# A change to a kernel

A Trainium2 kernel in raw Bass. Each change is traced through the code before it is run; then its result is given, and at the end why.

## The inputs

From the reference program:

~~~python
D_MODEL = 1024
BATCH = 1
SEQ = 256
DEPTH = 1
N_META = 16
ATTN_HEADS = 4
ATTN_HEAD_DIM = 64
ATTN_VALUE_DIM = 2 * ATTN_HEAD_DIM
ATTN_WIDTH = ATTN_HEADS * ATTN_VALUE_DIM
CONV_WIDTH = D_MODEL - ATTN_WIDTH
CONV_K = 3
MIX_WIDTH = ATTN_WIDTH + CONV_WIDTH
IN_PROJ_WIDTH = 3 * ATTN_WIDTH + 3 * CONV_WIDTH
N_EXPERTS = 16
EC_CAPACITY_FACTOR = 2
D_FF_EXPERT = 2 * D_MODEL
ROPE_THETA = 10000.0
Q_BLOCK = 128
NORM_EPS = 1e-6
N_BRANCHES = 4
BRANCH_WIDTH = 512
D_FF = 4 * D_MODEL
DN_HEADS = 4
DN_HEAD_DIM = 128
DN_CONV = 4
DN_CHUNK = 64
MLA_HEADS = 4
MLA_Q_RANK = 256
MLA_KV_RANK = 128
MLA_NOPE = 128
MLA_ROPE = 64
MLA_V = 128
MLA_QK_DIM = MLA_NOPE + MLA_ROPE
SG_GROUPS = 4
SG_GROUP_DIM = 128
SG_CHUNK = 128
FOX_HEADS = 4
FOX_HEAD_DIM = 128
D_IN = sum(IN_SPLITS)
_drawn_inputs = setup_inputs
def setup_inputs(seed=0):
    out = dict(first_inputs(seed))
    for name, value in second_inputs(seed + 1).items():
        if name != "x":
            out[name + "_2"] = value
    return out
def setup_inputs(seed=0):
    import zlib
    import numpy as np
    out = dict(_drawn_inputs(seed))
    spreads = {}
    factors = {'lambda_q1': 8.0,
     'attn_subln_g': 3.729,
     'ffn_norm_g': 3.964,
     'mla_q_norm_g_2': 6.351,
     'mla_kv_norm_g_2': 3.432,
     'mla_qk_q_g_2': 6.075,
     'mla_qk_k_g_2': 6.016,
     'fox_q_norm_g_2': 4.181,
     'fox_k_norm_g_2': 4.613,
     'dn_out_norm_g_2': 3.466,
     'sg_v_norm_g_2': 4.938,
     'sg_b_s_2': 3.411}
    for name, (base, spread) in spreads.items():
        noise = np.random.default_rng([zlib.crc32(name.encode()), seed]).standard_normal(out[name].shape)
        drawn = base * np.exp(spread * noise) if base else spread * noise
        out[name] = __import__('jax').numpy.asarray(drawn.astype(out[name].dtype))
    for name, factor in factors.items():
        out[name] = (out[name] * factor).astype(out[name].dtype)
    return out
~~~

## The kernel

This version passes the check below. Parts that the changes do not touch are left out, as marked.

~~~python
from contextlib import ExitStack
from itertools import cycle
import numpy as np
import concourse.bass as bass
from concourse import mybir
F32 = mybir.dt.float32
F32R = mybir.dt.float32r
I32 = mybir.dt.int32
ALU = mybir.AluOpType
ACT = mybir.ActivationFunctionType
AX = mybir.AxisListType.X
P = 128
D = 1024
L = 272
NM = 16
NE = 16
CAP = 34
EPS = 1e-6
TT = [(16, 128), (144, 128), (0, 16)]
C_ID, C_ONE, C_ROT, C_COS, C_SIN, C_IOTA = 0, 128, 256, 384, 656, 928
NCST = 992
K_TRIC, K_TRI, K_ONE, K_BLK, K_SEL, K_LEV, K_MB, K_INV = 0, 128, 256, 384, 512, 768, 1536, 1792
NK2 = 1824
W_N1, W_CONV, W_DT, W_ALOG, W_OUTG, W_QN, W_KVN, W_QG, W_KG = 0, 8, 56, 60, 64, 65, 67, 68, 260
W_SGB, W_FQ, W_FK, W_FB, W_N2, W_SGG = 452, 456, 457, 458, 462, 470
NW2 = 982
TWO_PI = 6.283185307179586
C1 = 6.28125
C2 = float(np.float32(0.0019350051879882812))
C3 = TWO_PI - C1 - C2
V_MIXG, V_CONV, V_SUB, V_LAM, V_WR = 0, 8, 20, 21, 277
V_N2 = 405
NVEC = 413
RING = 20
# ... lines 35 to 40 stand in the diff
P_QKV, P_NAT, P_GATE, P_BRANCH, P_OUT, P_FF1, P_FF2, P_END = 0, 12, 40, 72, 88, 96, 128, 160
BPOS = (0, 1, 3, 2)
PASSES = ((0, 0), (0, 1), (1, 0))
UNITS = [(fox, h, ti) for fox in (True, False) for h in range(4) for ti in range(2)]
def constants():
    c = np.zeros((P, NCST), np.float32)
    c[:, C_ID:C_ID + 128] = np.eye(P)
    c[:, C_ONE:C_ONE + 128] = 1.0
    for m in range(P):
        if m % 64 < 32:
            c[m + 32, C_ROT + m] = -1.0
        else:
            c[m - 32, C_ROT + m] = 1.0
    inv = (np.float32(10000.0) ** (-np.arange(0, 64, 2, dtype=np.float32) / np.float32(64))).astype(np.float32)
    ang = np.arange(L, dtype=np.float32)[:, None] * inv[None, :]
    c[:, C_COS:C_COS + L] = np.tile(np.cos(ang).T, (4, 1))
    c[:, C_SIN:C_SIN + L] = np.tile(np.sin(ang).T, (4, 1))
    c[:, C_IOTA:C_IOTA + 64] = np.arange(64)[None, :]
    return c
def constants_2():
    k = np.zeros((P, NK2), np.float32)
    j, i = np.arange(P)[:, None], np.arange(P)[None, :]
    k[:, K_TRIC:K_TRIC + 128] = (j <= i) & (j // 64 == i // 64)
    k[:, K_TRI:K_TRI + 128] = j <= i
    k[:, K_ONE:K_ONE + 128] = 1.0
    k[:, K_BLK:K_BLK + 128] = j // 64 == i // 64
    k[:64, K_SEL:K_SEL + 128] = 1.0
    k[64:, K_SEL + 128:K_SEL + 256] = 1.0
    for n in range(6):
        s = 1 << n
        k[:, K_LEV + 128 * n:K_LEV + 128 * n + 128] = (i // s % 2 == 1) & (j // s == i // s - 1)
    k[:, K_MB + 128:K_MB + 256] = np.where(i <= j, 0.0, -1e30)
    k[:, K_INV:K_INV + 32] = (np.float32(10000.0) ** (-np.arange(0, 64, 2, dtype=np.float32) / np.float32(64)))[None, :]
    return k
class Signals:
# ... lines 76 to 84 left out
    def mark(self, name, *event, by=1):
        self.count[name] = self.count.get(name, 0) + by
        if not self.final:
            assert event not in self.value, event
        self.value[event] = (name, self.count[name])
        return self.sem(name), by
    def at(self, *event):
        if not self.final:
            return None, 0
        name, n = self.value[event]
        return self.sem(name), n
# ... lines 96 to 100 left out
    def wait_ge(self, sem, value):
        if sem is not None and self.reached.get(sem.name, 0) < value:
            self.e.wait_ge(sem, value)
            self.reached[sem.name] = value
class Rehearsal:
    def then_inc(self, sem, by):
        return self
# ... lines 108 to 112 left out
    def wait_ge(self, sem, value):
        return self
# ... lines 115 to 120 left out
        before, self.held[bank] = self.held.get(bank), tile
# ... lines 122 to 125 left out
def bc(ap, axis, n):
    a = ap.unsqueeze(axis)
    shape = list(a.shape)
    shape[axis] = n
    return a.broadcast_to(shape)
class Memory:
    def __init__(self, nc):
        base = -(-nc.sbuf_base // 64) * 64
        nc_top = 57048
        def sb(name, col, cols, dt=F32):
            return nc.alloc_sbuf_tensor_at("sb_" + name, [P, cols], dt, offset=base + 4 * col)[:, :]
        self.cst = cst = sb("cst", 0, NCST)
        self.vec = vec = sb("vec", 992, 416)
        self.gbc = sb("gbc", 1408, 1024)
        hx = 2432
        self.H = sb("H", hx, 3072).rearrange("p (t d) -> p t d", t=3)
        self.sm = sb("sm", 5504, 768)
        self.posi = sb("posi", 6272, 8, I32)[:, 0:2]
        tab = sb("tab", 6280, 128)
        self.invf = sb("invf", 6408, 32)
        self.cosN = tab[:, 0:64].rearrange("p (t c) -> p t c", t=2)
        self.sinN = tab[:, 64:128].rearrange("p (t c) -> p t c", t=2)
        self.ident = cst[:, C_ID:C_ID + 128]
        self.ones = cst[:, C_ONE:C_ONE + 128]
        self.cosT = cst[:, C_COS:C_COS + L]
        self.sinT = cst[:, C_SIN:C_SIN + L]
        self.rotm = cst[:, C_ROT:C_ROT + 128]
        self.iota = cst[:, C_IOTA:C_IOTA + 64]
        self.wr = vec[:, V_WR:V_WR + 128].rearrange("p (k c) -> p k c", k=8)
        cells = [0]
        def small(n):
            cells[0] += n
            assert cells[0] <= 768
            return self.sm[:, cells[0] - n:cells[0]]
        def small2(n):
            return small(2 * n).rearrange("p (t c) -> p t c", t=2)
        self.ss, self.rs, self.mhalf = small(4), small(4), small(16)
        self.posf = small(2)
        self.ang, self.kk, self.rr = small(64), small(64), small(64)
        self.lt, self.l2, self.l3, self.lam = small(128), small(2), small(2), small(2)
        self.st = small(16)
        self.oss, self.osr = small(12), small(12)
        self.rt, self.m8 = small(12), small(8)
        self.fr = small(16)
        self.spx, self.spa = small2(8), small2(8)
        self.g8, self.lf, self.beta = small2(4), small2(4), small2(4)
        self.ea = small(4)
        self.GC, self.eg, self.ed, self.egl, self.bg = small(40), small(8), small(8), small(16), small(8)
        self.n8 = [small(8), small(8)]
        self.c4 = {key: small(4) for key in [(name, ti) for name in ("fq", "fk", "sg", "q", "k", "on") for ti in range(2)]}
# ... lines 176 to 182 stand in the diff
            at[0] += -(-n // 8) * 8
            if len(dims) == 1:
                v = v.rearrange("p (a b) -> p a b", a=dims[0])
            elif len(dims) == 2:
                v = v.rearrange("p (a b c) -> p a b c", a=dims[0], b=dims[1])
            return v
        at[0] = ring0 + 2048 * (WH_SLOT + 2)
        self.kT = take("kT", 4 * L, 4)
        self.qT = take("qT", 4 * L, 4)
        self.Am, self.AT = take("Am", 2 * L, 2), take("AT", 2 * 3 * 128, 2, 3)
        self.cv = take("cv", 2 * L, 2)
        self.Pm, self.up = take("Pm", 4 * L, 2, 2), take("up", 2 * (L + 2), 2)
        self.Osq = take("Osq", 512)
        self.O = take("O", 3 * 512, 3)
        mix0 = at[0]
        self.mixT = take("mixT", 8 * L, 8)
        hnlo = sb("hnlo", at[0], 8 * L, F32R).rearrange("p (a b) -> p a b", a=8)
        ar0 = ring0 + 2048 * RING
        assert at[0] + 8 * L <= ar0
        at[0] = mix0
        self.qraw, self.t1, self.t2 = take("qraw", 2 * L, 2), take("t1", 2 * L, 2), take("t2", 2 * L, 2)
        at[0] = ar0
        self.XN = take("XN", 3072, 3)
        self.V = sb("V", ar0, 3 * 512).rearrange("p (a b) -> p a b", a=3)
        self.hnT = take("hnT", 8 * L, 8)
        junk0 = at[0]
        self.junk = take("junk", 1024)
        self.hnp = [sb("hnhi", at[0], 8 * L, F32R).rearrange("p (a b) -> p a b", a=8), hnlo]
        at[0] += 8 * L
        self.cxs = take("cxs", L)
        self.ring_lo = [sb(f"ringlo{s}", ring0 + 2048 * s, 2048, F32R) for s in range(IN_SLOTS)]
        self.wh = [sb(f"wh{j}", ring0 + 2048 * WH_SLOT + 1024 * j, 1024, F32R) for j in range(4)] + [sb("wh4", junk0, 1024, F32R)]
        self.aT = self.gbc[:, 0:L + 6]
        self.wk = self.gbc[:, 280:280 + 2 * (L + 6)].rearrange("p (a b) -> p a b", a=2)
        at[0] = ar0
        self.XG = take("XG", 8 * 576, 8)
        self.S = sb("S", at[0], 2 * NE * CAP, F32R).rearrange("p (a b c) -> p a b c", a=2, b=NE)
        at[0] += 2 * NE * CAP
        self.GA, self.GT = take("GA", 256, 2), take("GT", 256, 2)
        at[0] = ar0 + 6272
# ... lines 223 to 228 left out
        hi = sb("XNhi", xn0, 2048, F32R).rearrange("p (t c) -> p t c", t=2)
        lo = [sb("XNlo0", xn0 + 2048, 1024, F32R), sb("XNlo1", hx + 2048, 1024, F32R)]
        self.XNp = [[hi[:, ti, :] for ti in range(2)], lo]
        at[0] = ring0
        hr = sb("hr", at[0], 4096, F32R).rearrange("p (q c) -> p q c", q=2)
# ... lines 234 to 236 left out
        late0 = at[0] = ring0 + 4096
# ... lines 238 to 241 left out
        assert raw0 == ring0 + 2048 * RAW_SLOT
        self.raw = [sb(f"raw{r}", raw0 + 1024 * r, 1024) for r in range(RAW)]
        at[0] = raw0 + 1024 * RAW
        KW = take("KW", NK2 + NW2)
        self.KW, self.KT, self.VW = KW, KW[:, 0:NK2], KW[:, NK2:NK2 + NW2]
        at[0] = ring0 + 2048 * WP_SLOT
        wp = sb("wp", at[0], WR * 2048, F32R).rearrange("p (w q c) -> p w q c", w=WR, q=2)
# ... lines 249 to 260 left out
        self.PT = sb("PT", hx + 2048, 512).rearrange("p (t c) -> p t c", t=2)
        self.CT1 = sb("CT1", hx + 2560, 512).rearrange("p (t c) -> p t c", t=2)
# ... lines 263 to 290 left out
        self.MK = self.KB
        self.MR = NN[:, 2560:3072].rearrange("p (t h d) -> p t h d", t=2, h=4)
        self.MV = self.KG
        self.Q1, self.Q2 = heads(Ff[:, 0:1024]), heads(Ff[:, 1024:2048])
        self.K1, self.K2 = heads(SUV[:, 0:1024]), heads(SUV[:, 1024:2048])
        self.rope_w = [RT[:, 128 * i:128 * i + 128].rearrange("p (h d) -> p h d", h=4) for i in range(4)]
        self.ST, self.SD, self.VN = heads(R4[:, 0:512]), heads(R4[:, 512:1024]), heads(R4[:, 2048:2560])
        self.ON = R1[:, 2048:3072].rearrange("p (t h d) -> p t h d", t=2, h=4)
        self.DM = self.Z.rearrange("p t c -> p (t c)").rearrange("p (j t c) -> p j t c", j=2, t=2)
        self.MB = self.KT[:, K_MB:K_MB + 256]
        self.R0 = R4[:, 0:256]
        self.SCs = [KDT[:, 256 * j:256 * j + 256] for j in range(4)]
        self.PTs = [self.SC[:, 0, :], self.SC[:, 1, :], self.PT[:, 0, :], self.PT[:, 1, :]]
        self.MT = NN[:, 0:2048].rearrange("p (m c) -> p m c", m=8)
        self.TM = self.SC
        at[0] = big0
        fh = sb("fh", at[0], 16384, F32R).rearrange("p (q m c) -> p q m c", q=2, m=32)
        self.fh = [fh[:, q] for q in range(2)]
        late = sb("late", late0, 7168)
        self.XB2 = late[:, 0:2048].rearrange("p (t c) -> p t c", t=2)
        self.tmp2 = [late[:, 2048:3072], late[:, 6144:7168]]
        self.RL = late[:, 3072:7168].rearrange("p (j q c) -> p j q c", j=8, q=2)
        assert late0 + 7168 <= raw0 and big0 + 16384 <= nc_top
    def first_piece(self, j):
        i = j // 2 if j < 8 else 6 + (j - 8) // 2
        c = slice(128 * (j % 2), 128 * (j % 2) + 128)
        w, hi, lo = (v.rearrange("p (k c) -> p k c", k=8) for v in (self.ring[i], self.wh[j % 5], self.ring_lo[i]))
        return w[:, :, c], hi, lo[:, :, c]
    def BT(self, i):
        return self.BTf[:, 1024 * BPOS[i]:1024 * BPOS[i] + 1024].rearrange("p (h c) -> p h c", h=4)
    def gate_room(self, i, m):
        at = (0, 2048, 2048, 0)[i] + m * 256
        return (self.R1 if i < 2 else self.R4)[:, at:at + 256]
def ring_slot(i):
# ... lines 325 to 330 stand in the diff
def raw_turn(n):
    return n if n <= 48 else n + 2 if n == 49 else n + 3
RAW_UQ, RAW_UKV = 49, 52
def pe_program(pe, m, sig, banks):
    e, at, mark = pe.e, sig.at, sig.mark
    PS, ident = m.PS, m.ident
    def room(bank, *tile):
        before = banks.put(bank, *tile)
        if before is not None:
            pe.wait_ge(*at("out", *before))
        return bank
    pe.wait_ge(*at("ident"))
    for ti, (c0, n) in enumerate(TT):
        for half in range(2):
            b = room(2 * ti + half, "hnT1", ti, half)
            pe.wait_ge(*at("xn1", ti))
            for k in range(4):
                c = half * 4 + k
                ins = e.transpose(PS[:, b, k * 128:k * 128 + n], m.XN[0:n, ti, c * 128:c * 128 + 128], ident[0:n, 0:n])
            ins.then_inc(*mark("pe_turn", "in", "hnT1", ti, half))
    def first(j):
        pe.wait_ge(*at("first hi", j))
        pe.wait_ge(*at("first lo", j))
        return m.first_piece(j)[1:]
    def proj(tile, bank, j):
        b = room(bank, *tile)
        hi = m.first_piece(j)[1]
        pe.wait_ge(*at("first hi", j))
        for k in range(8):
            e.matmul(PS[:, b, 0:L], hi[:, k, :], m.hnp[0][:, k, :], start=(k == 0), stop=False)
        hi, lo = first(j)
        for k in range(8):
            e.matmul(PS[:, b, 0:L], lo[:, k, :], m.hnp[0][:, k, :], start=False, stop=False)
        for ti in range(3):
# ... lines 365 to 381 left out
    for ti, (c0, n) in enumerate(TT):
        b = room((6, 7, 6)[ti], "V", ti)
        if ti < 2:
            for k in range(8):
                pe.wait_ge(*at("w", 4 + k // 4))
                ins = e.matmul(PS[0:n, b, :], m.hnT[:, k, c0:c0 + n], m.ring[4 + k // 4][:, (k % 4) * 512:(k % 4) * 512 + 512],
                               start=(k == 0), stop=(k == 7))
        else:
            for k in range(2):
                for g in range(4):
                    o = (2 * (g % 2) + k) * 512
                    ins = e.matmul(PS[32 * g:32 * g + n, b, :], m.hnT[:, 2 * g + k, c0:c0 + n],
                                   m.ring[4 + g // 2][:, o:o + 512], start=(k == 0), stop=(k == 1), tile_position=(0, 32 * g))
# ... lines 395 to 446 left out
    def out_tile(ti, db, bank):
# ... lines 448 to 452 left out
        for c in range(8):
            pe.wait_ge(*at("w", 12 + c // 2))
            w = m.ring[ring_slot(12 + c // 2)]
# ... lines 456 to 473 left out
    for c in range(4):
        for g in range(4):
            ch, db = 4 * (g % 2) + c, g // 2
            w = m.ring[ring_slot(12 + ch // 2)]
# ... lines 478 to 493 left out
    logits(0, 4)
    logits(2, 5)
    turn_normed(1, 2, 3)
    logits(1, 6)
    b = room(7, "affT")
    for ti, (c0, n) in enumerate(TT):
        pe.wait_ge(*at("aff", ti))
        ins = e.transpose(PS[0:16, b, c0:c0 + n], m.af[0:n, ti, :], ident[0:n, 0:n])
    ins.then_inc(*mark("pe_out", "in", "affT"))
    b = room(7, "ranksT")
    pe.wait_ge(*at("ranks"))
    for ti, (c0, n) in enumerate(TT[:2]):
        ins = e.transpose(PS[0:n, b, ti * 16:ti * 16 + 16], m.aT[0:16, c0:c0 + n], ident[0:16, 0:16])
    ins.then_inc(*mark("pe_out", "in", "ranksT"))
    misc = cycle((5, 6, 7))
    def gather(c):
        for half in range(2):
            b = room((4, 6)[c % 2] + half, "xg", c, half)
            for ti in range(2):
                pe.wait_ge(*at("xn hi", ti))
                pe.wait_ge(*at("xn lo", ti))
                pe.wait_ge(*at("slots", half, ti))
                for q in range(2):
                    ins = e.matmul(PS[:, b, 0:272], m.XNp[q][ti][:, c * 128:c * 128 + 128], m.S[:, ti, 8 * half:8 * half + 8, :],
                                   start=(ti == 0 and q == 0), stop=(ti == 1 and q == 1))
            ins.then_inc(*mark("pe_moe", "in", "xg", c, half))
    def gate_up(ex):
        r0 = CAP * ex
        for k in range(8):
            if ex == 0:
                if k < 7:
                    gather(k + 1)
                pe.wait_ge(*at("xg pad"))
                pe.wait_ge(*at("out", "xg", k, 0))
                pe.wait_ge(*at("out", "xg", k, 1))
# ... lines 529 to 535 stand in the diff
                        ins = e.matmul(PS[64 * g:64 * g + 64, b, :], m.XG[:, k, r0:r0 + 64],
                                       m.ring[s][:, (2 * g + q) * 512:(2 * g + q) * 512 + 512], start=(k == 0), stop=(k == 7))
                ins.then_inc(*mark("pe_moe", "used", slot))
    def gates(p):
        b = room(next(misc), "gt", p)
        for ti in range(2):
            pe.wait_ge(*at("gated", p, ti))
            ins = e.transpose(PS[:, b, ti * 128:ti * 128 + 128], m.GA[:, ti, :], ident)
        ins.then_inc(*mark("pe_moe", "in", "gt", p))
    def scatter(p):
        pe.wait_ge(*at("out", "gt", p))
        pe.wait_ge(*at("out", "y", 2 * p + 1))
        for ti in range(2):
            for db in range(2):
                b = room(next(misc), "sc", p, ti, db)
                e.matmul(PS[:, b, :], m.GT[:, ti, :], m.Y[:, db * 512:db * 512 + 512], start=True, stop=True).then_inc(*mark("pe_moe", "in", "sc", p, ti, db))
    def turn_hidden(ex):
        for q in range(2):
            b = room(next(misc), "ht", ex, q)
            pe.wait_ge(*at("out", "gu", ex, q, 1))
            for i in range(4):
                ins = e.transpose(PS[:, b, i * 128:i * 128 + 128], m.SL[:, q, i * 128:i * 128 + 128], ident)
            ins.then_inc(*mark("pe_moe", "in", "ht", ex, q))
    def down(ex):
        b = room(4, "y", ex)
        pe.wait_ge(*at("out", "ht", ex, 0))
        pe.wait_ge(*at("out", "ht", ex, 1))
# ... lines 563 to 569 stand in the diff
                    ins = e.matmul(PS[64 * g:64 * g + 64, b, :], m.HT[:, c % 8, (c // 8) * 64:(c // 8) * 64 + 64],
                                   m.ring[s][:, a * 1024 + g * 512:a * 1024 + g * 512 + 512], start=(c == 0), stop=(c == 15))
            ins.then_inc(*mark("pe_moe", "used", slot))
    gather(0)
    for ex in range(NE):
        gate_up(ex)
        if ex % 2 == 0:
            if ex >= 2:
                scatter(ex // 2 - 1)
            gates(ex // 2)
        turn_hidden(ex)
        down(ex)
    scatter(NE // 2 - 1)
    rot = cycle(range(6))
    def turn_two(src, name):
        for ti in range(2):
            for half in range(2):
                b = room(next(rot), name, ti, half)
                pe.wait_ge(*at(name, ti))
                for k in range(4):
                    c = half * 4 + k
                    ins = e.transpose(PS[:, b, k * 128:k * 128 + 128], src[:, ti, c * 128:c * 128 + 128], ident)
                ins.then_inc(*mark("pe_norm", "in", name, ti, half))
    def normed(name):
        for ti in range(2):
            for half in range(2):
                pe.wait_ge(*at(name + " hi", ti, half))
                pe.wait_ge(*at(name + " lo", ti, half))
    def piece(n):
        pe.wait_ge(*at("hi", n))
        pe.wait_ge(*at("lo", n))
        return m.wp_hi[n % WR], m.wp_lo[n % WR]
    def tile3(b, K, lhs, rhs):
        for k in range(K):
            for q, (p1, p2) in enumerate(PASSES):
# ... lines 605 to 639 left out
    def turn4(srcs, after, *tile, rows=128):
        b = room(next(rot), *tile)
        for event in after:
            pe.wait_ge(*at(*event))
# ... lines 644 to 669 left out
    for ti in range(2):
        nat(11 + 2 * ti)
        nat(12 + 2 * ti)
        for w, (src, name) in enumerate(((m.N[:, ti, 0:4], "qn"), (m.N[:, ti, 4:8], "kn"), (m.KB[:, ti], "kb"), (m.QD[:, ti], "qd"))):
            turned = [("out", "N", t_, q) for t_ in range(2) for q in range(3)]
            turn4([src[:, h, :] for h in range(4)], [(name, ti), *turned], "T4", ti, w).then_inc(*mark("pe_gdn", "in", "T4", ti, w))
# ... lines 676 to 928 left out
def act_program(act, m, sig, banks, t):
    e, at, mark, now = act.e, sig.at, sig.mark, sig.now
    PS, H = m.PS, m.H
    e.dma_start(H[:, 0, :], t["x"][:, 0, :]).then_inc(*mark("ld_x0", "x", 0, by=16))
    e.dma_start(H[:, 1, :], t["x"][:, 1, :]).then_inc(*mark("ld_x1", "x", 1, by=16))
    e.dma_start(m.cst[:, 0:256], t["cst"][:, 0:256]).then_inc(*mark("ld_ident", "ident", by=16))
    e.dma_start(H[0:NM, 2, :], t["meta"]).then_inc(*mark("ld_x2", "x", 2, by=16))
    e.dma_start(m.vec[:, 0:NVEC], t["vec"]).then_inc(*mark("ld_vec", "vec", by=16))
    e.dma_start(m.cst[:, 256:], t["cst"][:, 256:]).then_inc(*mark("ld_cst", "rotm", by=16))
    e.dma_start(m.gbc, t["gbc"][0]).then_inc(*mark("ld_gbc", "gbc", 0, by=16))
# ... lines 939 to 985 left out
    def turned_probs(u):
# ... lines 987 to 991 left out
        src = PS[:, b, 0:256].rearrange("p (k c) -> p k c", k=2)[:, :, 0:n]
        e.copy(m.AT[:, u % 2, 0:2, 0:n], src).then_inc(*mark("act_attn", "AT half", u))
# ... lines 994 to 1033 left out
    def normed_turned(ti):
# ... lines 1035 to 1037 left out
        src = PS[:, b, :].rearrange("p (k c) -> p k c", k=4)[:, :, 0:n]
        e.copy(m.hnT[:, 0:4, c0:c0 + n], src).then_inc(*mark("act_out", "out", "hnT2", ti, 0))
# ... lines 1040 to 1066 left out
    e.dma_start(m.gbc, t["gbc"][1]).then_inc(*mark("ld_gbc", "gbc", 1, by=16))
# ... lines 1068 to 1077 left out
    for ex in range(NE):
        for q in range(2):
            act.wait_ge(*at("used", expert_slot(ex, 14)))
# ... lines 1081 to 1085 left out
        if ex > 0:
            act.wait_ge(*at("used", expert_slot(ex - 1, 23)))
        e.copy(m.HT[:, 0:4, :], PS[:, b, :].rearrange("p (k c) -> p k c", k=4)).then_inc(*mark("act_moe", "out", "ht", ex, 0))
        if ex == NE - 1:
# ... lines 1090 to 1093 left out
        act.wait_ge(*at("used", expert_slot(ex, 23)))
# ... lines 1095 to 1112 left out
    e.dma_start(m.SW, t["sgw"]).then_inc(*mark("ld_sgw", "sgw", by=16))
# ... lines 1114 to 1127 left out
    def nat(s):
# ... lines 1129 to 1132 left out
        for ti in range(2):
            src = PS[:, 6 + ti, :]
            act.wait_ge(*(at("in", "nat", g, 0) if ti == 0 else at("nat", s)))
            if g == 0:
                ins = e.copy(m.MS[:, ti, :], src)
            elif g == 1:
                ins = e.activation(m.Z[:, ti, :], src, ACT.Silu)
            elif g == 2:
                ins = e.activation(m.SU[:, ti, :], src, ACT.Gelu_apprx_tanh)
            elif g == 3:
                ins = e.activation(m.SV[:, ti, :], src, ACT.Gelu_apprx_tanh)
            else:
                ins = e.copy(m.F[:, g - 4, ti, :], src)
# ... lines 1146 to 1148 left out
    act.wait_ge(*at("sp abs"))
    e.activation(m.spa, m.spa, ACT.Exp, scale=-1.0).then_inc(*mark("act_gdn", "sp exp"))
# ... lines 1151 to 1154 left out
    act.wait_ge(*at("sp one"))
    e.activation(m.spa, m.spa, ACT.Ln).then_inc(*mark("act_gdn", "sp ln"))
# ... lines 1157 to 1242 left out
    def latent_q():
        for ti in range(2):
            for nb in range(2):
                act.wait_ge(*at("in", "mq", ti, nb))
                src = PS[:, banks.of("mq", ti, nb), 0:384].rearrange("p (h d) -> p h d", h=2)
                for ti_ in range(2):
                    act.wait_ge(*at("out", "W", 0, ti_))
                e.copy(m.MQ[:, ti, 2 * nb:2 * nb + 2, :], src).then_inc(*mark("act_side", "out", "mq", ti, nb))
    def latent_kv():
        for ti in range(2):
            for nb in range(2):
                act.wait_ge(*at("in", "mkv", ti, nb))
                src = PS[:, banks.of("mkv", ti, nb), :].rearrange("p (h d) -> p h d", h=2)
                e.copy(m.MK[:, ti, 2 * nb:2 * nb + 2, :], src[:, :, 0:128]).then_inc(*mark("act_side", "mk", ti, nb))
                e.copy(m.MV[:, ti, 2 * nb:2 * nb + 2, :], src[:, :, 128:256]).then_inc(*mark("act_side", "out", "mkv", ti, nb))
# ... lines 1258 to 1355 left out
    for ti in range(2):
        for db in range(2):
            act.wait_ge(*at("out", "ff2", ti, db))
            e.dma_start(t["out"][:, ti, db * 512:db * 512 + 512], H[:, ti, db * 512:db * 512 + 512]).then_inc(*mark("st_out", "stored", ti, db, by=16))
# ... lines 1360 to 1378 left out
def dve_program(dve, m, sig, banks, t):
    e, at, mark, now = dve.e, sig.at, sig.mark, sig.now
# ... lines 1381 to 1383 left out
    for ti, (c0, n) in enumerate(TT):
        rs = m.rs[0:n, ti:ti + 1]
        dve.wait_ge(*at("ss1", ti))
        e.tensor_scalar(rs, m.ss[0:n, ti:ti + 1], 1.0 / D, EPS, ALU.mult, ALU.add).then_inc(*mark("dve_norm", "ms1", ti))
# ... lines 1388 to 1390 left out
    for ti, (c0, n) in enumerate(TT):
        for half in range(2):
            dve.wait_ge(*at("in", "hnT1", ti, half))
            src = PS[:, banks.of("hnT1", ti, half), :].rearrange("p (k c) -> p k c", k=4)[:, :, 0:n]
            g = bc(m.vec[:, V_MIXG + half * 4:V_MIXG + half * 4 + 4], 2, n)
            e.tensor_tensor(m.hnT[:, half * 4:half * 4 + 4, c0:c0 + n], src, g, ALU.mult).then_inc(*mark("dve_norm", "out", "hnT1", ti, half))
# ... lines 1397 to 1416 left out
    for i, (c, src) in enumerate(((C1, ang), (C2, rr), (C3, rr))):
        dve.wait_ge(*now("dve_norm"))
        e.scalar_tensor_tensor(rr, kk, -c, src, ALU.mult, ALU.add).then_inc(*mark("dve_norm", "less turns", i))
# ... lines 1420 to 1456 left out
    def values_sum():
        dve.wait_ge(*at("V quarter"))
        dve.wait_ge(*at("in", "V", 2))
        for g in range(3):
            event = ("out", "V", 2) if g == 2 else ("V sum", g)
            dve.wait_ge(*now("dve_attn"))
            e.tensor_tensor(m.V[0:NM, 2, :], m.V[0:NM, 2, :], PS[32 * g:32 * g + NM, banks.of("V", 2), :], ALU.add).then_inc(*mark("dve_attn", *event))
# ... lines 1464 to 1484 left out
    def conv(i):
# ... lines 1486 to 1489 left out
        src = PS[:, banks.of("conv", i), 0:L]
        if part == 1:
# ... lines 1492 to 1497 left out
            e.tensor_tensor(m.up[:, j, 1:L + 1], src, m.cxs, ALU.mult).then_inc(*mark("dve_attn", "out", "conv", i))
# ... lines 1499 to 1503 left out
        elif part == 2:
# ... lines 1505 to 1508 left out
            e.tensor_tensor(m.mixT[:, 4 + mo, :], src, m.cv[:, j, :], ALU.mult).then_inc(*mark("dve_attn", "out", "conv", i))
# ... lines 1510 to 1540 left out
    def normed(ti):
# ... lines 1542 to 1544 left out
        e.tensor_scalar(rs, m.ss[0:n, ti:ti + 1], 1.0 / D, EPS, ALU.mult, ALU.add).then_inc(*mark("dve_out", "ms2", ti))
# ... lines 1546 to 1551 left out
    def normed_turned(ti):
        c0, n = TT[ti]
        dve.wait_ge(*at("in", "hnT2", ti, 1))
        src = PS[:, banks.of("hnT2", ti, 1), :].rearrange("p (k c) -> p k c", k=4)[:, :, 0:n]
        e.tensor_copy(m.hnT[:, 4:8, c0:c0 + n], src).then_inc(*mark("dve_out", "out", "hnT2", ti, 1))
# ... lines 1557 to 1619 left out
    e.memset(m.XG[:, :, NE * CAP:576], 0.0).then_inc(*mark("dve_route", "xg pad"))
# ... lines 1621 to 1635 left out
    for ex in range(NE):
        p = ex // 2
        for q in range(2):
            dve.wait_ge(*at("out", "gu", ex, q, 0))
            dve.wait_ge(*at("used", expert_slot(ex, 15)))
# ... lines 1641 to 1652 left out
        if ex > 0:
            dve.wait_ge(*at("used", expert_slot(ex - 1, 23)))
# ... lines 1655 to 1657 left out
    scattered(NE // 2 - 1)
    def turned(name, gcol, tmps):
        for ti in range(2):
            for half in range(2):
                dve.wait_ge(*at("in", name, ti, half))
                tm = tmps[ti][:, half * 512:half * 512 + 512].rearrange("p (k c) -> p k c", k=4)
                src = PS[:, banks.of(name, ti, half), :].rearrange("p (k c) -> p k c", k=4)
                e.tensor_tensor(tm, src, bc(gcol[:, half * 4:half * 4 + 4], 2, 128), ALU.mult).then_inc(*mark("dve_norm2", "out", name, ti, half))
# ... lines 1666 to 1671 left out
    for ti in range(2):
        dve.wait_ge(*at("gbc", 1))
        dve.wait_ge(*at("out", "y", NE - 1))
        e.tensor_tensor(m.XB[:, ti, :], H[:, ti, :], m.gbc, ALU.mult).then_inc(*mark("dve_norm2", "hg", ti))
    for ti in range(2):
        x, y, z = m.fr[:, ti:ti + 1], m.fr[:, 2 + ti:3 + ti], m.fr[:, 4 + ti:5 + ti]
        dve.wait_ge(*at("sx", ti))
        e.tensor_scalar(x, x, 1.0 / D, EPS, ALU.mult, ALU.add).then_inc(*mark("dve_norm2", "mean h", ti))
        dve.wait_ge(*at("power h", ti))
        dve.wait_ge(*at("sy", ti))
        e.scalar_tensor_tensor(z, y, 1.0 / D, x, ALU.mult, ALU.mult).then_inc(*mark("dve_norm2", "mean hg", ti))
# ... lines 1683 to 1693 left out
    for i in range(12):
# ... lines 1695 to 1702 left out
        for k in range(1, 4):
            dve.wait_ge(*now("dve_conv"))
            event = ("conv2", i) if k == 3 else ("conv2 tap", i, k)
            e.scalar_tensor_tensor(m.cc[:, j, :], m.cb[:, j, k:k + 256], cw(k), m.cc[:, j, :], ALU.mult, ALU.add).then_inc(*mark("dve_conv", *event))
# ... lines 1707 to 1710 left out
    def sums_of(c, s3, *event):
        dve.wait_ge(*at("squares", *event))
        e.tensor_reduce(c, s3, AX, ALU.add).then_inc(*mark("dve_side", "sums", *event))
    def mean_of(c, mean, *event):
        dve.wait_ge(*at("sums", *event))
        e.tensor_scalar(c, c, mean, EPS, ALU.mult, ALU.add).then_inc(*mark("dve_side", "mean", *event))
# ... lines 1717 to 1721 left out
    e.tensor_tensor(spx[:, :, 0:4], m.MS[:, :, 448:452], bc(m.VW[:, W_DT:W_DT + 4], 1, 2), ALU.add).then_inc(*mark("dve_gdn", "sp dt"))
    e.tensor_tensor(spx[:, :, 4:8], m.MS[:, :, 456:460], bc(m.VW[:, W_FB:W_FB + 4], 1, 2), ALU.add).then_inc(*mark("dve_gdn", "sp fb"))
    dve.wait_ge(*now("dve_gdn"))
    e.tensor_scalar(spx[:, :, 4:8], spx[:, :, 4:8], -1.0, None, ALU.mult).then_inc(*mark("dve_gdn", "sp x"))
    dve.wait_ge(*now("dve_gdn"))
    e.scalar_tensor_tensor(spa, spx, -1.0, spx, ALU.mult, ALU.max).then_inc(*mark("dve_gdn", "sp abs"))
    dve.wait_ge(*at("sp exp"))
    e.tensor_scalar(spa, spa, 1.0, None, ALU.add).then_inc(*mark("dve_gdn", "sp one"))
    dve.wait_ge(*at("sp ln"))
    e.scalar_tensor_tensor(spa, spx, 0.0, spa, ALU.max, ALU.add).then_inc(*mark("dve_gdn", "sp"))
# ... lines 1732 to 1753 left out
    for q in range(2):
        dve.wait_ge(*at("in", "dec", q))
        for r in range(4):
            event = ("out", "dec", q) if r == 3 else ("decay", q, r)
            e.tensor_scalar(m.DT[:, 4 * q + r, :], PS[:, banks.of("dec", q), r * 128:r * 128 + 128],
                            m.GC[:, 4 * q + r:4 * q + r + 1], 0.0, ALU.subtract, ALU.min).then_inc(*mark("dve_gdn", *event))
# ... lines 1760 to 1764 left out
    def scaled(dst, src, c, W, *event):
        e.tensor_tensor(dst, src, bc(c, 2, W), ALU.mult).then_inc(*mark("dve_gdn", *event))
# ... lines 1767 to 1790 left out
    for name, dst in (("LT", m.LT), ("QK", m.QK)):
        for ti in range(2):
            dve.wait_ge(*at("in", name, ti))
            e.tensor_tensor(dst[:, 4 * ti:4 * ti + 4, :], PS[:, banks.of(name, ti), :].rearrange("p (h c) -> p h c", h=4),
# ... lines 1795 to 1808 left out
    def latent_turn(ti):
        dve.wait_ge(*at("in", "ct", ti))
        for i in range(3):
            dst = m.CT1[:, i, ti * 128:ti * 128 + 128] if i < 2 else m.CT2[:, ti * 128:ti * 128 + 128]
            event = ("out", "ct", ti) if i == 2 else ("ct", ti, i)
            e.tensor_scalar(dst, PS[:, banks.of("ct", ti), i * 128:i * 128 + 128], m.VW[:, W_QN + i:W_QN + i + 1], None, ALU.mult).then_inc(*mark("dve_side", *event))
# ... lines 1815 to 1823 left out
    def sg_mix(ti):
        dve.wait_ge(*at("in", "sgm", ti))
        dve.wait_ge(*at("out", "nat", 2, ti))
        for g in range(4):
            u = m.SU[:, ti, g * 128:g * 128 + 128]
            event = ("out", "sgm", ti) if g == 3 else ("sg part", ti, g)
            e.scalar_tensor_tensor(u, PS[:, banks.of("sgm", ti), g * 128:g * 128 + 128], m.VW[:, W_SGB + g:W_SGB + g + 1], u,
                                   ALU.add, ALU.mult).then_inc(*mark("dve_side", *event))
# ... lines 1832 to 1944 left out
    def row_decay(h):
        dve.wait_ge(*at("in", "rd", h))
        for ti in range(2):
            nk = 128 * ti + 128
            event = ("out", "rd", h) if ti else ("dm half", h)
            e.scalar_tensor_tensor(m.DM[:, h % 2, ti, 0:nk], PS[:, banks.of("rd", h), 0:nk], m.GC[:, 32 + 4 * ti + h:33 + 4 * ti + h],
                                   m.MB[:, 256 - nk:256], ALU.subtract, ALU.subtract, reverse1=True).then_inc(*mark("dve_attn2", *event))
# ... lines 1952 to 2064 left out
    for ti in range(2):
# ... lines 2066 to 2069 left out
        e.tensor_scalar(x, x, 1.0 / D, EPS, ALU.mult, ALU.add).then_inc(*mark("dve_norm2", "mean h2", ti))
# ... lines 2071 to 2097 left out
def pool_program(pool, m, sig, banks, t):
    e, at, mark, now = pool.e, sig.at, sig.mark, sig.now
# ... lines 2100 to 2152 left out
    def squares(src, G, W, *event):
# ... lines 2154 to 2156 left out
        e.tensor_tensor(m.SQ[:, 0:G * W].rearrange("p (g w) -> p g w", g=G), src, src, ALU.mult).then_inc(*mark("pool_side", "squares", *event))
        last[:] = [event]
    def power(c, G, *event):
        pool.wait_ge(*at("mean", *event))
        pool.wait_ge(*now("pool_side"))
        e.tensor_tensor(c, c, mhalf[:, 0:G], ALU.pow).then_inc(*mark("pool_side", "power", *event))
# ... lines 2163 to 2220 left out
    def rope_nat(x, ti, *event):
# ... lines 2222 to 2226 left out
        for i, (a, b) in enumerate(((x1, cs), (x2, sn), (x2, cs), (x1, sn))):
            pool.wait_ge(*now("pool_side"))
            e.tensor_tensor(w[i], a, b, ALU.mult).then_inc(*mark("pool_side", "turned part", i, *event))
        pool.wait_ge(*now("pool_side"))
        e.tensor_tensor(x1, w[0], w[1], ALU.subtract).then_inc(*mark("pool_side", "turned first", *event))
        pool.wait_ge(*now("pool_side"))
        e.tensor_tensor(x2, w[2], w[3], ALU.add).then_inc(*mark("pool_side", *event))
# ... lines 2234 to 2279 left out
def sp_program(sp, m, sig, banks, t):
    e, at, mark = sp.e, sig.at, sig.mark
    e.dma_start(m.posi, t["pos"]).then_inc(*mark("ld_pos", "positions", by=16))
    e.dma_start(m.invf, t["kw2"][:, K_INV:K_INV + 32]).then_inc(*mark("ld_pos", "invf", by=16))
    def used(i):
        if i < 4:
            return "in", "kq", 2 * i + 1
        if i < 6:
            return "in", "V", 2
        if i < 12:
            return "in", "conv", 2 * (i - 6) + 1
        if i < 16:
            return "in", "wo", 1, 1
        return "used", i
    def freed(i):
        s = ring_slot(i)
        if i < IN_SLOTS:
            return []
        if i < 16:
            return [used(i - IN_SLOTS)]
        if i >= 16 + RING:
            return [used(i - RING)]
        if s < 4:
            return [("in", "wo", 1, 1)]
        if s < IN_SLOTS:
            return [used(s)]
        if s < WH_SLOT + 2:
            return [("in", "conv", 11)]
        if s < 17:
            return [("in", "o", 2), ("out", "conv", 11), ("o sums", 2)]
        return [("in", "wo", 1, 1), ("meta rows",)]
    def fetch(i, src):
        s = ring_slot(i)
        if i == 0:
            sp.wait_ge(*at("x", 0))
            sp.wait_ge(*at("x", 1))
        elif i == 1:
            sp.wait_ge(*at("ident"))
            sp.wait_ge(*at("vec"))
            sp.wait_ge(*at("x", 2))
# ... lines 2320 to 2337 stand in the diff
            sp.wait_ge(*at("used", last_of(RAW_SLOT + r // 2)))
        else:
            sp.wait_ge(*at(*done[r - RAW]))
        e.dma_start(m.raw[r % RAW][:, 0:src.shape[1]], src).then_inc(*mark(f"raw{r % RAW}", "raw", r, by=16))
        done[r] = freed
    for n in range(P_END):
        if n == 49:
            for k in range(2):
                fetch_raw(RAW_UQ + k, t["w2_uq"][k], ("in", "mq", 1, 1))
        elif n == 50:
            fetch_raw(RAW_UKV, t["w2_ukv"], ("in", "mkv", 1, 1))
        fetch_raw(raw_turn(n), t["w2"][n], ("lo", n))
        if n == 2:
            sp.wait_ge(*at("used", last_of(RAW_SLOT + 1)))
            sp.wait_ge(*at("used", last_of(RAW_SLOT + 2)))
            e.dma_start(m.KW, t["kw2"]).then_inc(*mark("ld_kw2", "kw2", by=16))
def program(nc, t):
    ctx = ExitStack()
    with ctx:
        m = Memory(nc)
        m.PS = ctx.enter_context(nc.psum_tensor("PS", [P, 8, 512], F32))
        sig = Signals(lambda name: ctx.enter_context(nc.semaphore(name)))
        banks = Banks()
        pe_program(Lane(Rehearsal()), m, sig, banks)
        act_program(Lane(Rehearsal()), m, sig, banks, t)
        dve_program(Lane(Rehearsal()), m, sig, banks, t)
        pool_program(Lane(Rehearsal()), m, sig, banks, t)
        sp_program(Lane(Rehearsal()), m, sig, banks, t)
        sig.begin()
        banks.begin()
        block = ctx.enter_context(nc.Block())
        @block.sync
        def _(e):
            sp_program(Lane(e), m, sig, banks, t)
        @block.scalar
        def _(e):
            act_program(Lane(e), m, sig, banks, t)
        @block.vector
        def _(e):
            dve_program(Lane(e), m, sig, banks, t)
        @block.gpsimd
        def _(e):
            pool_program(Lane(e), m, sig, banks, t)
        @block.tensor
        def _(e):
            pe_program(Lane(e), m, sig, banks)
def pack_T(w):
    K, N = w.shape
    return np.ascontiguousarray(w.reshape(K // 128, 128, N // 256, 256).transpose(2, 1, 0, 3)).reshape(N // 256, 128, -1)
def pack_N(w):
    K, N = w.shape
    a = w.reshape(K // 512, 4, 128, N // 512, 512).transpose(3, 0, 2, 1, 4)
    return np.ascontiguousarray(a).reshape(-1, 128, 2048)
def tiles(w):
    return np.ascontiguousarray(w.reshape(8, 128, -1, 128).transpose(2, 1, 0, 3)).reshape(-1, 128, 1024)
def blocks(w):
    return np.ascontiguousarray(w.reshape(4, 2, 128, -1, 512).transpose(3, 0, 2, 1, 4)).reshape(-1, 128, 1024)
def pack_R(w):
    K, N = w.shape
    return np.ascontiguousarray(w.reshape(K // 256, 2, 128, N).transpose(0, 2, 1, 3)).reshape(-1, 128, 2 * N)
def col(v):
    return np.ascontiguousarray(v.reshape(-1, 128).T)
def layout(i):
    a = {}
    a["x"] = np.ascontiguousarray(i["x"][0].reshape(2, 128, D).transpose(1, 0, 2))
    a["meta"] = np.ascontiguousarray(i["meta_tokens"])
    a["cst"] = constants()
    w = i["w_in"][0]
    order = [w[:, 512:1024], w[:, 0:512]]
# ... lines 2407 to 2414 stand in the diff
    for m in range(4):
        for k in range(3):
            v[:, V_CONV + 3 * m + k] = cw[k, 128 * m:128 * m + 128]
    v[:, V_SUB] = i["attn_subln_g"][0]
    for j, n in enumerate(("lambda_q1", "lambda_k1", "lambda_q2", "lambda_k2")):
        v[:, V_LAM + 64 * j:V_LAM + 64 * j + 64] = i[n][0][None, :]
    v[:, V_WR:V_WR + 128] = i["w_router"][0].reshape(8, 128, 16).transpose(1, 0, 2).reshape(128, 128)
    v[:, V_N2:V_N2 + 8] = col(i["norm2_g_2"][0])
    a["vec"] = v
    g = np.zeros((2, P, D), np.float32)
    g[0] = i["ffn_norm_g"][0][None, :]
    g[1] = i["final_norm_g"][None, :]
    a["gbc"] = g
    a["pos"] = np.ascontiguousarray(i["positions_2"][0].reshape(2, 128).T)
    w = i["w_in_2"][0]
    q_, z_, a_, b_, cq, ckv, kr, su, sv, fq, ff, gt = np.split(
        w, np.cumsum([1536, 512, 4, 4, 256, 128, 64, 512, 512, 1536, 4])[:11], axis=1)
    misc = np.concatenate([cq, ckv, kr, a_, b_, ff, np.zeros((D, 52), np.float32)], 1)
    rows = lambda w: w.reshape(-1, 128, 1024)
    a["w2"] = np.concatenate([
        tiles(q_), blocks(np.concatenate([misc, z_, su, sv, fq], 1)), tiles(gt),
        *(x.reshape(4, 128, 4, 2, 128).transpose(2, 1, 3, 0, 4).reshape(4, 128, 1024) for x in i["w_branch_2"][0]),
        rows(i["w_out_2"][0]), tiles(i["w_ff1_2"][0]), rows(i["w_ff2_2"][0])])
    a["w2_uq"] = np.ascontiguousarray(i["mla_w_uq_2"][0].reshape(2, 128, 768))
    a["w2_ukv"] = np.ascontiguousarray(i["mla_w_ukv_2"][0])
    a["sgw"] = np.ascontiguousarray(i["sg_w_s_2"][0].transpose(2, 0, 1))
    v = np.zeros((P, NW2), np.float32)
    v[:, W_N1:W_N1 + 8] = col(i["norm1_g_2"][0])
    v[:, W_CONV:W_CONV + 48] = i["dn_conv_w_2"][0].reshape(4, 12, 128).transpose(2, 1, 0).reshape(128, 48)
    v[:, W_DT:W_DT + 4] = i["dn_dt_bias_2"][0][None, :]
    v[:, W_ALOG:W_ALOG + 4] = i["dn_a_log_2"][0][None, :]
    v[:, W_OUTG] = i["dn_out_norm_g_2"][0]
    v[:, W_QN:W_QN + 2] = col(i["mla_q_norm_g_2"][0])
    v[:, W_KVN] = i["mla_kv_norm_g_2"][0]
# ... lines 2449 to 2454 left out
    v[:, W_SGG:W_SGG + 512] = i["sg_v_norm_g_2"][0].reshape(1, 512)
    a["kw2"] = np.concatenate([constants_2(), v], 1)
    return a
def kernel(**inputs):
    import concourse.bacc as bacc
    from concourse.bass_utils import run_bass_kernel_spmd
    arrays = layout({n: np.asarray(a) for n, a in inputs.items()})
    nc = bacc.Bacc("TRN2", target_bir_lowering=False, num_devices=1, dynamic_dma_scratch_size=1024)
    t = {n: nc.dram_tensor(f"in_{n}", a.shape, mybir.dt.from_np(a.dtype), kind="ExternalInput").ap()
         for n, a in arrays.items()}
    t["out"] = nc.dram_tensor("out_y", (P, 2, D), F32, kind="ExternalOutput").ap()
# ... lines 2466 to 2468 left out
    return np.ascontiguousarray(y.transpose(1, 0, 2)).reshape(1, 256, D)
~~~

## The check

Each version is built for the chip and then run in the instruction-level simulator with its race detector on. The run must end, and the outputs must be finite and agree with the reference within bounds. A version can fail by a data race, a semaphore race, a deadlock, NaN or inf, wrong values, a read of memory that it has not written, or a refusal by the build. The simulator fills memory that was never written with NaN and refuses most reads of bytes that still belong to an earlier tile. The race detector takes semaphore waits and drains, with what follows from them, as order. Queue order serves between TensorE's matmuls and transposes, except in the row-tile case below; on another engine it does not order a compute instruction's write after an earlier compute instruction's read, whatever the distance. It also counts as data races, when nothing orders them, two engines on one PSUM bank and 32-partition quadrant, reads included; two matmuls from different row tiles of one tiling mode into one bank and quadrant; and two Pool instructions in which different Q7 cores both read or both write the same 16 partitions, the cores being counted from each operand's start partition. A wait on an engine's compute instruction covers its earlier compute instructions. Most reads of SBUF or PSUM bytes last written under another tensor's name are refused, padding included.

## Change 1, to the kernel above

~~~diff
--- before.py
+++ after.py
@@ -35,6 +35,7 @@
 IN_SLOTS = 12
 WH_SLOT = 12
 ROUND = tuple(range(4, 20)) + tuple(range(4))
+HALVED = (28, 16 + 24 * 16 - 2)
 RAW = 3
 WR = 4
 RAW_SLOT, WP_SLOT = 8, 11
@@ -176,7 +177,8 @@
         self.c1 = {key: small(1) for key in [(name, ti) for name in ("cq", "ckv", "kr") for ti in range(2)]}
         self.sr = small(12)
         ring0 = 6440
-        self.ring = [sb(f"ring{s}", ring0 + 2048 * s, 2048) for s in range(RING)]
+        self.ring_pair = [sb(f"ring{s}", ring0 + 4096 * s, 4096) for s in range(RING // 2)]
+        self.ring = [self.ring_pair[s // 2][:, 2048 * (s % 2):2048 * (s % 2) + 2048] for s in range(RING)]
         at = [ring0]
         def take(name, n, *dims):
             v = sb(name, at[0], n)
@@ -325,6 +327,8 @@
     return i % IN_SLOTS if i < 16 else ROUND[(i - 16) % RING]
 def expert_slot(ex, k):
     return 16 + 24 * ex + k
+def brought(i):
+    return i if i - i % 2 in HALVED else i - i % 2
 def last_of(s):
     last = expert_slot(NE - 1, 23)
     return max(i for i in range(last - RING + 1, last + 1) if ring_slot(i) == s)
@@ -529,7 +533,7 @@
             for mat in range(2):
                 slot = expert_slot(ex, 2 * k + mat)
                 s = ring_slot(slot)
-                pe.wait_ge(*at("w", slot))
+                pe.wait_ge(*at("w", brought(slot)))
                 for q in range(2):
                     b = room(2 * mat + q, "gu", ex, q, mat) if k == 0 else 2 * mat + q
                     for g in range(2):
@@ -563,7 +567,7 @@
         for s8 in range(8):
             slot = expert_slot(ex, 16 + s8)
             s = ring_slot(slot)
-            pe.wait_ge(*at("w", slot))
+            pe.wait_ge(*at("w", brought(slot)))
             for a in range(2):
                 c = 2 * s8 + a
                 for g in range(2):
@@ -2320,18 +2324,25 @@
             sp.wait_ge(*at("rotm"))
         for event in freed(i):
             sp.wait_ge(*at(*event))
-        dst = m.ring[s] if len(src.shape) == 2 else m.ring[s].rearrange("p (a d) -> p a d", a=src.shape[1])
-        e.dma_start(dst, src).then_inc(*mark(f"ring{s}", "w", i, by=16))
+        e.dma_start(m.ring[s], src).then_inc(*mark(f"ring{s}", "w", i, by=16))
+    def fetch_pair(i, src):
+        if i in HALVED:
+            fetch(i, src[:, 0:2048])
+            fetch(i + 1, src[:, 2048:4096])
+        else:
+            s = ring_slot(i)
+            for event in freed(i) + freed(i + 1):
+                sp.wait_ge(*at(*event))
+            e.dma_start(m.ring_pair[s // 2], src).then_inc(*mark(f"ring{s}", "w", i, by=16))
     for i in range(12):
         fetch(i, t["w_in"][i])
     for i in range(4):
         fetch(12 + i, t["w_out"][i])
     for ex in range(NE):
         for k in range(8):
-            fetch(expert_slot(ex, 2 * k), t["w_gate"][ex, k * 128:k * 128 + 128, :])
-            fetch(expert_slot(ex, 2 * k + 1), t["w_up"][ex, k * 128:k * 128 + 128, :])
-        for s in range(8):
-            fetch(expert_slot(ex, 16 + s), t["w_down"][ex, 256 * s:256 * s + 256, :].rearrange("(a p) d -> p a d", p=128))
+            fetch_pair(expert_slot(ex, 2 * k), t["w_gate_up"][ex, k])
+        for s in range(4):
+            fetch_pair(expert_slot(ex, 16 + 2 * s), t["w_down"][ex, s])
     done = {}
     def fetch_raw(r, src, freed):
         if r < RAW:
@@ -2407,8 +2418,8 @@
     tri = [w[:, o + 128 * m:o + 128 * m + 128] for m in range(4) for o in (1536, 2560, 2048)]
     a["w_in"] = np.concatenate([pack_T(order[0]), pack_T(order[1]), pack_N(w[:, 1024:1536]), pack_T(np.concatenate(tri, 1))])
     a["w_out"] = pack_R(i["w_out"][0])
-    for n in ("w_gate", "w_up", "w_down"):
-        a[n] = np.ascontiguousarray(i[n][0])
+    a["w_gate_up"] = np.concatenate([i[n][0].reshape(NE, 8, 128, 2048) for n in ("w_gate", "w_up")], 3)
+    a["w_down"] = np.ascontiguousarray(i["w_down"][0].reshape(NE, 4, 4, 128, D).transpose(0, 1, 3, 2, 4)).reshape(NE, 4, 128, 4 * D)
     v = np.zeros((P, NVEC), np.float32)
     v[:, V_MIXG:V_MIXG + 8] = col(i["mix_norm_g"][0])
     cw = i["conv_w"][0]
~~~

### Trace

1. Hunks in order.
 - `HALVED = (28, 16 + 24 * 16 - 2)` is (28, 398).
 - `Memory.ring` becomes ten tensors of 4096 columns, named ring0 to ring9. `self.ring[s]` is a half of `ring_pair[s // 2]`.
 - `brought(i)` gives the fill index whose semaphore event stands for i.
 - `gate_up` and `down` wait on `at("w", brought(slot))`.
 - `fetch` loses its 3-D destination form. `fetch_pair` issues one DMA for two slots, marking only `ring{s}` of the even slot.
 - `layout` replaces three arrays with `w_gate_up` and `w_down`.

2. Addresses. Pair s starts at `ring0 + 4096 * s`; slot 2s starts there and slot 2s+1 starts 2048 columns later. Slot 13 is `ring_pair[6][:, 2048:4096]`, at ring0 + 24576 + 2048 = ring0 + 2048·13, as before. Slot 19 ends at ring0 + 40960, which is still `ar0 = ring0 + 2048 * RING`. No column moves, so the space is unchanged. The slice is a unit-step view, so `rearrange("p (k c) -> p k c", k=8)` in `first_piece` and the slices `[:, (2 * g + q) * 512:...]` still stay inside one half.

3. Do two consecutive fills always land in one pair tensor? For i ≥ 16 the slot is `ROUND[(i - 16) % RING]`, with ROUND = 4..19, 0..3. Fill 16 gives 4 and 17 gives 5; 30 and 31 give 18 and 19; 32 and 33 give 0 and 1; 36 and 37 give 4 and 5 again; 398 has index 382 % 20 = 2, so slots 6 and 7. An even i always has an even s, and i+1 has s+1, because ROUND starts even and 20 is even. `ring_pair[s // 2]` therefore holds exactly both.

4. Data layout, gate and up. `reshape(NE, 8, 128, 2048)` puts row k·128+p at [ex, k, p]. Concatenation on axis 3 gives (16, 8, 128, 4096), gate in columns 0–2047 and up in 2048–4095. `t["w_gate_up"][ex, k]` is [128, 4096], the shape of the pair. The reader uses `slot = expert_slot(ex, 2 * k + mat)`, with mat 0 in the even half. The halves agree.

5. Data layout, down. The old slot s8 held rows 256·s8 + 128a + p, with a in 0..1. The new reshape (NE, 4, 4, 128, D) and transpose (0, 1, 3, 2, 4) give, for pair s, row 512s + 128a' + p at column a'·1024. The even slot 2s gets a' = 0, 1, rows 512s + 128a. The odd slot 2s+1 gets a' = 2, 3, rows 512s + 256 + 128a. With s = 3: slot 7 holds rows 1792 onward, equal to 256·7. `fetch_pair(expert_slot(ex, 16 + 2 * s), ...)` matches `expert_slot(ex, 16 + s8)`.

6. Does dropping the 3-D branch in `fetch` break the first sixteen fills? `pack_T` and `pack_N` end as (·, 128, 2048), with 2 + 2 + 2 + 6 = 12 entries, and `pack_R` as (4, 128, 2048). Each indexed source is [128, 2048]. The halved sources `src[:, 0:2048]` and `src[:, 2048:4096]` have that shape as well. All `fetch` destinations are 2-D.

7. Are all awaited events marked? For expert 0, PE asks `brought(16)` = 16 and `brought(17)` = 16; `fetch_pair(16)` marks ("w", 16). For k = 6, slots 28 and 29: `i - i % 2` is 28, in HALVED, so each waits on its own event, and `fetch` marks both. A middle trip: expert 8, slot 208 + 15 = 223, waits on 222. The last: 398 and 399 are marked separately. Fills 0 to 15 keep their own events. The printed waits on "w" with an index of 16 or more are only the two changed ones; whether a left-out line has another is not shown.

8. Semaphore values. ring4 takes 16 from fill 4, 32 from fill 16 and 48 from fill 36. Could fill 36 still overlap 16 and feed its wait? Fill 36 comes after `freed(36) + freed(37)`, that is used 16 and used 17; PE waited on ("w", 16) before the matmuls that mark those, so 32 had been reached. Fill 16 follows ("in", "V", 2), marked after PE waited on ("w", 4).
 The odd semaphores: ring7 takes 16 from fill 7 and 32 only from fill 399; ring17 takes 16 from fill 29 and nothing more. In between, slot 7 is refilled under ring6, and the two counts do not mix. The Trainium skill asks for the full multiple of 16 and warns against two in-flight DMAs sharing a semaphore; here a ring semaphore's next DMA is issued only after its previous count has been consumed.

9. Can the wider DMA overwrite an odd slot still in use? It waits on both lists before issue.
 - Fills 18 and 19 (slots 6, 7) wait on conv 1 and conv 3; 22 and 23 on conv 9 and conv 11.
 - Fills 24 and 25 (slots 12, 13, under the `wh` pieces) wait on conv 11.
 - Fills 26 and 27 (slots 14, 15) both wait on o 2, conv 11 out and "o sums" 2.
 - Fills 28 and 29 differ: slot 16 on those three, slot 17 on wo 1,1 and "meta rows". This pair is split, and `fetch` still waits per slot.
 - Fills 30 and 31 wait on wo 1,1 and "meta rows"; 32 to 35 on wo 1,1.
 - From 36 on, `used(i - RING)` is taken for each half, and PE still marks `"used", slot` for every slot.

10. Can joining two waits close a cycle? Pair i needs used(i-20) and used(i-19). The PE work for those needs w of pair i-20 or earlier, already issued on SP, and results of other engines that depend on weights no later than that in PE order. At i = 36, the wait is on slots 16 and 17, k = 0 of expert 0; PE also runs `gather(1)` there, which needs no ring fill. At the end, 398 waits on used 378 and 399 on used 379, both of expert 15's gate/up (376 is its first). The early pairs wait on V, conv and wo, whose weights are fills 4 to 15, issued before. No wait points forward.

11. Name rule and late reuse. `ring_lo` and `wh` overlay ring bytes under other names, but each pair or half DMA rewrites every column of its slot under the ring name before an expert matmul reads it. In slots 16 and 17, fills 28 and 29 are two writes under one name, ring8, each with its own wait before its read.
 Raw staging: r = 0 waits on used(last_of(8)), fill 380; its pair DMA landed in both halves before fill 380 could be used, so no write of slots 8 or 9 is still pending when `raw` overwrites slot 8. Odd slots keep their own `used` event, so later overlays that wait on it remain ordered after the read too.

12. Legality. Each pair is a plain fp32 HBM-to-SBUF copy from SP, 128 partitions, 16 KiB contiguous per partition, no cast or transpose. That is far below the 65,535 descriptors per engine the Trainium skill gives as the limit.

13. Weighing. The riskiest access is the PE read of an odd half, such as slot 17, on the even semaphore's event. It is closed by `e.dma_start(m.ring_pair[s // 2], src).then_inc(*mark(f"ring{s}", "w", i, by=16))`, one completion for both halves, with `freed(i) + freed(i + 1)` guarding the overwrite. No fault was found in the printed lines; the remaining doubt is an unseen use of an odd "w" event or of the removed arrays. The forecast is a pass.

Verdict before the run: it passes the check (chance of passing: 94 in 100).

### Result

The version passed the check. It also gave the right result on a Trainium2 chip.

## Why change 1 passed

A near version read memory that it had not written, or went out of bounds:

~~~text
RuntimeError: Attempt to read data for sbuf tensor sb_ring4_61 (id: 18) accessed memory that's potentially conflicting with
  - sb_pair2_79 (line 137, 
~~~

From that version to this one:

~~~diff
--- before.py
+++ after.py
@@ -178,6 +178,6 @@
         self.sr = small(12)
         ring0 = 6440
-        self.ring = [sb(f"ring{s}", ring0 + 2048 * s, 2048) for s in range(RING)]
-        self.ring_pair = [sb(f"pair{s}", ring0 + 4096 * s, 4096) for s in range(RING // 2)]
+        self.ring_pair = [sb(f"ring{s}", ring0 + 4096 * s, 4096) for s in range(RING // 2)]
+        self.ring = [self.ring_pair[s // 2][:, 2048 * (s % 2):2048 * (s % 2) + 2048] for s in range(RING)]
         at = [ring0]
         def take(name, n, *dims):
~~~

The easiest break was the double naming of the ring bytes. The pair DMA writes `m.ring_pair[s // 2]`, while the expert matmuls read `m.ring[s]`. The check's statement decides it: most reads of bytes last written under another tensor's name are refused. `self.ring = [self.ring_pair[s // 2][:, ...]` makes each slot a view of the pair tensor, so write and read share one name.

The near version allocated both `ring{s}` and `pair{s}`. Its `sb_pair2` covers ring0 + 8192 to ring0 + 12288, which is slots 4 and 5, so it contains `sb_ring4`. Fill 16 goes to slot 4 and is the first to go out as a pair. The message names both tensors, though not the instruction; the refused read is likely the first gate matmul of expert 0. The addresses are equal in both versions, so that is a naming refusal; the near version on a chip is not run.

The order holds too. The pair DMA waits on `freed(i) + freed(i + 1)` before it overwrites either half. PE waits on `brought(slot)`, the completion event of the DMA that filled both halves; the DMA skill page says the full increment means all data has landed.

The trace in hindsight. The forecast was right. Step 2 set out the view and its addresses, and step 11 applied the name rule, observing that each pair or half DMA rewrites its slot under the ring name before an expert matmul reads it. Steps 8 and 9 closed the semaphore counts and the overwrite order. Recounted: slot 13 at ring0 + 26624, fill 398 in slot 6, fill 399 in slot 7, `last_of(8)` = 380. Steps 7 and 13 left open whether an omitted line waits on an odd "w" event or uses a removed array; the completed run settles that none breaks the build or the run. The chip result separately shows right values there.

To carry over. When two buffers are merged so that one DMA fills both, check that every reader takes a view of the tensor the DMA writes, that it waits on that DMA's event, and that the DMA first waits for the last readers of both halves.
